# A change to a kernel

A Trainium2 kernel in Tile. Each change is traced through the code before it is run; then its result is given, and at the end why.

## The inputs

From the reference program:

~~~python
D_MODEL = 1024
BATCH = 1
SEQ = 512
DEPTH = 1
D_MIX = D_MODEL
HEAD_DIM = 64
ATTN_HEADS = (D_MIX // 2) // HEAD_DIM
ATTN_DIM = ATTN_HEADS * HEAD_DIM
CONV_DIM = D_MIX - ATTN_DIM
CONV_K = 3
IDX_HEADS = 8
IDX_DIM = 64
IDX_SCALE = (IDX_DIM ** -0.5) * (IDX_HEADS ** -0.5)
TOPK_KEYS_MAX = 256
QUERY_BLOCK = 128
ROPE_THETA = 500000.0
ROPE_DIM = HEAD_DIM // 4
N_EXPERTS = 64
TOP_K_EXPERTS = 8
EXPERT_DIM = 256
SHARED_DIM = 256
ROUTED_SCALE = 2.5
DISPATCH_BLOCK = 128
EPS = 1e-6
IN_SPLITS = (CONV_DIM, CONV_DIM, CONV_DIM, ATTN_DIM, ATTN_DIM, ATTN_DIM,
             IDX_HEADS * IDX_DIM, IDX_DIM, IDX_HEADS)
IN_COLS = sum(IN_SPLITS)
DEPTH_2 = 2
CHUNK = 64
Q_BLOCK = 128
N_MIXERS = 2
N_A = (DEPTH_2 + 1) // 2
N_B = DEPTH_2 // 2
MLA_HEADS = 8
MLA_NOPE = 128
MLA_ROPE = 64
MLA_V = 128
MLA_Q_RANK = 384
MLA_KV_RANK = 256
MLA_IN = MLA_Q_RANK + MLA_KV_RANK + MLA_ROPE
ROPE_THETA_2 = 10000.0
DIFF_HEADS = 8
DIFF_HEAD_DIM = 64
DIFF_V = 2 * DIFF_HEAD_DIM
def setup_inputs(seed=0):
    out = dict(first_inputs(seed))
    for name, value in second_inputs(seed + 1).items():
        if name != "x":
            out[name + "_2"] = value
    return out
def setup_inputs(seed=0):
    import zlib
    import numpy as np
    out = dict(_drawn_inputs(seed))
    spreads = {}
    factors = {'q_norm_g': 8.0,
     'k_norm_g': 8.0,
     'kidx_norm_g': 5.12,
     'mla_g_q_2': 8.0,
     'mla_g_kv_2': 8.0,
     'diff_lam_k1_2': 2.908,
     'diff_lam_q2_2': 56.472,
     'diff_lam_k2_2': 200.0,
     'diff_g_sub_2': 70.75}
    for name, (base, spread) in spreads.items():
        noise = np.random.default_rng([zlib.crc32(name.encode()), seed]).standard_normal(out[name].shape)
        drawn = base * np.exp(spread * noise) if base else spread * noise
        out[name] = __import__('jax').numpy.asarray(drawn.astype(out[name].dtype))
    for name, factor in factors.items():
        out[name] = (out[name] * factor).astype(out[name].dtype)
    return out
~~~

## The kernel

This version passes the check below. Parts that the changes do not touch are left out, as marked.

~~~python
import math
from contextlib import ExitStack, contextmanager
import numpy as np
import concourse.bass as bass
import concourse.tile as tile
from concourse import mybir
from concourse.bass import IndirectOffsetOnAxis
from concourse._compat import with_exitstack
F32 = mybir.dt.float32
F32R = mybir.dt.float32r
BF16 = mybir.dt.bfloat16
I32 = mybir.dt.int32
AF = mybir.ActivationFunctionType
OP = mybir.AluOpType
AX = mybir.AxisListType
PSUM = bass.MemoryType.PSUM
DRAM = bass.MemoryType.DRAM
S = 512
D = 1024
NT = 4
HEADS = 8
NE = 64
CAP = 128
DFF = 2816
ALPHA = 4.0 ** 0.25
LAMBDA_INIT = 0.8 - 0.6 * math.exp(-0.3)
NEG = -1e30
SLOTS = 22
FIX, PAIRS = 2, 16
# ... lines 30 to 39 stand in the diff
CONV_FIRST, FILL = 20, 1.2
def _consts():
    c = {}
    c["ident"] = np.eye(128, dtype=np.float32)
    half = 8
    inv = (np.float32(500000.0) ** (-np.arange(half, dtype=np.float32) / np.float32(half))).astype(np.float32)
    c["invf"] = np.ascontiguousarray(np.broadcast_to(inv, (128, half)))
    invm = (np.float32(10000.0) ** (-np.arange(0, 64, 2, dtype=np.float32) / np.float32(64))).astype(np.float32)
    ang = (np.arange(S, dtype=np.float32)[:, None] * invm[None, :]).astype(np.float32).astype(np.float64)
    cos = np.cos(ang).astype(np.float32)
    sin = np.sin(ang).astype(np.float32)
    tab = np.concatenate([cos, cos, -sin, sin], axis=1)
    c["rope_m"] = np.ascontiguousarray(tab.reshape(NT, 128, 128).transpose(1, 0, 2))
    q = np.arange(128)[:, None]
    j = np.arange(512)[None, :] - 384
    dist = -np.abs(q - j).astype(np.float32)
    chunk = (j // 64) <= (q // 64)
    c["alibi"] = np.where(chunk, dist, np.float32(NEG)).astype(np.float32)
    c["cmask"] = np.where(chunk[:, 384:], np.float32(0), np.float32(NEG)).astype(np.float32)
    c["causal"] = np.where(j[:, 384:] <= q, np.float32(0), np.float32(NEG)).astype(np.float32)
    return c
class _Stream:
    def __init__(self, k, jobs, raw=4, ahead=1):
        self.k, self.jobs = k, jobs
        self.raw, self.ahead = raw, ahead
        self.nd = self.ns = self.ng = 0
        self.rawt, self.hl = {}, {}
        self.order = False
    def _load(self):
        ap = self.jobs[self.nd][0]
        if callable(ap):
            ap = ap()
        t = self.k.slot(F32, "wraw")
        if isinstance(ap, list):
            n, vs = 0, []
            for x in ap:
                v, n = self._part(t, n, x)
                vs.append(v)
            self.rawt[self.nd] = (t, n, vs)
        else:
            v, n = self._part(t, 0, ap)
            self.rawt[self.nd] = (t, n, v)
        self.nd += 1
    def _part(self, t, o, ap):
        shp = list(ap.shape)
        n = 1
        for s in shp[1:]:
            n *= s
        v = t[:shp[0], o:o + n]
        if len(shp) == 3:
            v = v.rearrange("p (a b) -> p a b", b=shp[2])
        elif len(shp) == 4:
            v = v.rearrange("p (a b c) -> p a b c", b=shp[2], c=shp[3])
        if len(shp) == 4:
            for i in range(shp[1]):
                self.k.nc.sync.dma_start(out=v[:, i], in_=ap[:, i])
        else:
            self.k.nc.sync.dma_start(out=v, in_=ap)
        return v, o + n
    def _split(self):
        i = self.ns
        kind = self.jobs[i][1]
        if kind:
            t, n, v = self.rawt.pop(i)
            H, L = self.k.slot(F32R, "wh"), self.k.slot(F32R, "wl")
            self.k.split(H[:, :n], L[:, :n], t[:, :n], eng=self.k.nc.gpsimd if kind == "pool" else None)
            self.hl[i] = (H, L, n, v)
        self.ns += 1
    def pump(self, freed):
        while self.nd < len(self.jobs) and self.nd < freed + self.raw:
            if callable(self.jobs[self.nd][0]) and not self.order:
                break
            self._load()
    def more(self):
        if self.ns < len(self.jobs):
            if self.ns not in self.rawt:
                self.pump(self.ns)
            self._split()
            self.pump(self.ns)
    def get(self):
# ... lines 120 to 122 left out
        while self.ns < len(self.jobs) and self.ns <= i + self.ahead:
# ... lines 124 to 126 left out
        if not self.jobs[i][1]:
            t, n, v = self.rawt.pop(i)
            return v
        f = i + 1
        while f < self.ns and self.jobs[f][1]:
            f += 1
        self.pump(f)
        H, L, n, v = self.hl.pop(i)
# ... lines 135 to 137 left out
        for x in v:
            out.append(self._view(H, L, o, x))
# ... lines 140 to 154 left out
class _K:
    def __init__(self, ctx, tc, a, out):
        self.tc, self.nc, self.a, self.out = tc, tc.nc, a, out
        self.heap = ctx.enter_context(tc.tile_pool(name="heap", bufs=SLOTS))
        self.todo = []
# ... lines 160 to 168 left out
    def slot(self, dt=F32, name="s", shape=None):
        t = self.heap.tile([128, 2048], dt, name=name, tag="h")
        return t
    def ps(self):
        return self.psum.tile([128, 512], F32, name="b", tag="b")
    def sm(self, shape, name, dt=F32, bufs=None):
        return self.small.tile(shape, dt, name=name, bufs=bufs)
# ... lines 176 to 181 left out
    def split(self, H, L, x, scale=None, eng=None):
        nc = self.nc
        if scale is None:
            nc.scalar.activation(H, x, AF.Copy)
            (eng or nc.vector).tensor_tensor(out=L, in0=x, in1=H.bitcast(F32), op=OP.subtract)
        else:
            nc.scalar.activation(H, x, AF.Copy, scale=scale)
            nc.vector.scalar_tensor_tensor(L, x, scale, H.bitcast(F32), op0=OP.mult, op1=OP.subtract)
    def mm3(self, ps, s, m, start, stop):
        mm = self.nc.tensor.matmul
        mm(ps, s[0], m[1], start=start, stop=False)
        mm(ps, s[1], m[0], start=False, stop=False)
        mm(ps, s[0], m[0], start=False, stop=stop)
    def tr(self, ps, x):
        self.nc.tensor.transpose(ps, x, self.ident[:x.shape[0], :x.shape[0]])
    def rsqrt(self, v, n, scale, eps, name):
        V = self.nc.vector
        t = self.sm([128, n], "rs_t")
        V.tensor_scalar(t, v, scale, eps, OP.mult, OP.add)
# ... lines 201 to 225 left out
    def trs(self, H, L, srcs, scale=None):
        n = len(srcs)
        ps = self.ps()
        for i, s in enumerate(srcs):
# ... lines 230 to 234 left out
        self.split(H, L, v, scale)
    def tick(self):
        self.todo[:] = [g for g in self.todo if next(g, self) is not self]
    def drain(self):
        while self.todo:
            self.tick()
    def proj(self, hT, nk, tiles, n=512, hook=None, w=None):
        ps = [self.ps() for _ in range(NT)]
        for kc0 in tiles:
# ... lines 244 to 246 left out
            for kk in range(wH.shape[1]):
                kc = kc0 + kk
                xH, xL = hT(kc)
                for tt in range(NT):
                    q = slice(tt * 128, tt * 128 + 128)
                    self.mm3(ps[tt][:, :n], (xH[:, q], xL[:, q]), (wH[:, kk], wL[:, kk]), kc == 0, kc == nk - 1)
                self.tick()
        return ps
    def by_tile(self, part, done, early=()):
# ... lines 256 to 258 left out
        for tt in range(NT):
            pss = part(tt)
            step()
            if early and tt == NT - 1:
                early.pop(0)()
            gens.append(done(tt, *pss))
            next(gens[-1])
        while gens:
            step()
            if gens and early:
                early.pop(0)()
    def part(self, hT, ps, tt, ws):
        q = slice(tt * 128, tt * 128 + 128)
        ks = [(kc0 + kk, w[0][:, kk], w[1][:, kk]) for kc0, w in ws for kk in range(w[0].shape[1])]
        for i, (kc, wH, wL) in enumerate(ks):
# ... lines 274 to 276 left out
    def begin(self, xT):
        def f():
            self.head = []
            self.st.raw, self.st.ahead = 3, 0
            for _ in range(2):
                w, ps = self.st.get(), [self.ps() for _ in range(2)]
                self.cols(xT, w, ps, slice(0, 256))
                self.head.append((w, ps))
# ... lines 285 to 291 left out
    def begun(self, xT):
        w, ps = self.head.pop(0)
        self.cols(xT, w, ps, slice(256, 512))
        return ps
    def chunks(self, name, n):
        t = {}
        def f(kc, cnt=1):
            j = kc // 4
            if j not in t:
                t[j] = [self.slot(F32R, name + x).rearrange("p (a b) -> p a b", b=512) for x in "hl"]
# ... lines 302 to 316 left out
    def tok_tiles(self, name):
        t = [self.slot(F32, name) for _ in range(2)]
# ... lines 319 to 330 left out
    def plan_attn(self):
# ... lines 332 to 336 left out
        for i, w in enumerate(first):
# ... lines 338 to 345 left out
        V = self.nc.vector
# ... lines 347 to 350 left out
        V.tensor_tensor(out=A, in0=t[:, :, 0:16], in1=bc(cc), op=OP.mult)
        V.tensor_tensor(out=B[:, :, 0:8], in0=t[:, :, 8:16], in1=bc(ss[:, 0:8]), op=OP.mult)
        V.tensor_tensor(out=B[:, :, 8:16], in0=t[:, :, 0:8], in1=bc(ss[:, 8:16]), op=OP.mult)
        V.tensor_tensor(out=t[:, :, 0:16], in0=A, in1=B, op=OP.add)
    def rope_tables(self):
        nc, V = self.nc, self.nc.vector
# ... lines 357 to 363 left out
        V.tensor_tensor(out=ang, in0=pf[:, :, None].to_broadcast([128, NT, 8]),
                        in1=inv[:, None, :].to_broadcast([128, NT, 8]), op=OP.mult)
# ... lines 366 to 384 left out
        V.tensor_tensor(out=ra, in0=ra, in1=r, op=OP.max)
# ... lines 386 to 395 left out
    def heads_T(self, dst, ps, g=None, scale=None):
        nc, V = self.nc, self.nc.vector
# ... lines 398 to 405 left out
        def put(tt, t):
            H, L = dst(0, 4)
            q = slice(tt * 128, tt * 128 + 128)
            self.trs(H[:, :, q], L[:, :, q], [t[:, c * 128:c * 128 + 128] for c in range(4)], scale)
        for tt in range(NT):
# ... lines 411 to 417 left out
            else:
                nc.scalar.activation(t, ps[tt], AF.Copy)
# ... lines 420 to 427 left out
    def attn_block(self):
        nc, V, a, st = self.nc, self.nc.vector, self.a, self.st
        ccol = self.sm([128, 8], "ccol", bufs=1)
        nc.sync.dma_start(out=ccol, in_=a["c"][0].rearrange("(p k) -> p k", k=8))
        brow = self.slot(F32, "brow")
        nc.scalar.dma_start(out=brow[0:1, :], in_=a["b_ada"][:, 0:2048])
        st.raw, st.ahead = 2, 1
        st.pump(0)
        X = self.tok_tiles("x")
        xin = a["x"][0].rearrange("(t p) d -> p t d", p=128)
        for tt in range(NT):
            nc.sync.dma_start(out=X(tt), in_=xin[:, tt])
        g1 = self.slot(F32, "g1")
        self.row(g1[:, :1024], a["norm1_g"], 0, 1024)
        cs = self.sm([128, 8], "cs", bufs=1)
        nc.scalar.activation(cs, ccol, AF.Silu)
        cb = g1[:, 1024:].rearrange("p (k m) -> p k m", m=128)
        V.tensor_copy(cb, cs[:, :, None].to_broadcast([128, 8, 128]))
        ones = self.const.tile([128, 128], F32, name="ones_f")
        V.memset(ones, 1.0)
        self.moe_consts()
        st.raw = 6
        st.pump(0)
        ss = self.sm([128, NT], "ss1", bufs=1)
        junk = self.slot(F32, "junk")
        for tt in range(NT):
            nc.scalar.activation(junk[:, :1024], X(tt), AF.Square, accum_out=ss[:, tt:tt + 1])
        r1 = self.rsqrt(ss, NT, 1.0 / D, 1e-6, "r1")
        ab = self.slot(F32, "ab")
        A1, B1 = ab[:, :1024], ab[:, 1024:]
        hT = self.chunks("ht", 8)
        def ada(n):
            ps = self.ps()
            nc.tensor.matmul(ps, ones[0:1, :], brow[0:1, n * 512:n * 512 + 512], start=True, stop=False)
            for j in range(2):
                w = st.get()
                for kk in range(4):
                    kc = 4 * j + kk
                    nc.tensor.matmul(ps, cb[:, kc, :], w[:, kk, :], start=False, stop=kc == 7)
            c = slice((n % 2) * 512, (n % 2) * 512 + 512)
            if n < 2:
                V.tensor_copy(B1[:, c], ps)
                for tt in range(NT):
                    V.tensor_tensor(out=X(tt)[:, c], in0=X(tt)[:, c], in1=B1[:, c], op=OP.add)
                return
            V.scalar_tensor_tensor(A1[:, c], ps, 1.0, g1[:, c], op0=OP.add, op1=OP.mult)
            for tt in range(NT):
                x = X(tt)[:, c]
                V.scalar_tensor_tensor(x, x, r1[:, tt:tt + 1], A1[:, c], op0=OP.mult, op1=OP.mult)
        def turn(n):
            for tt in range(NT):
                H, L = hT(4 * n, 4)
                q = slice(tt * 128, tt * 128 + 128)
                self.trs(H[:, :, q], L[:, :, q],
                         [X(tt)[:, (4 * n + i) * 128:(4 * n + i) * 128 + 128] for i in range(4)])
        ada(2)
        ada(0)
        gain = {}
        for n in ("q_norm_g", "k_norm_g", "kidx_norm_g"):
            gain[n] = self.const.tile([128, 64], F32, name=n)
            self.row(gain[n], a[n], 0, 64)
        wa = st.get()
        ada(3)
        turn(0)
        psq = [self.ps() for _ in range(NT)]
        def first(w, ks):
            for kc in ks:
                xH, xL = hT(kc)
                for tt in range(NT):
                    q = slice(tt * 128, tt * 128 + 128)
                    self.mm3(psq[tt], (xH[:, q], xL[:, q]), (w[0][:, kc % 4], w[1][:, kc % 4]), kc == 0, kc == 7)
        self.rope_tables()
        first(wa, (0, 1))
        ada(1)
        first(wa, (2, 3))
        turn(1)
        caus = self.const.tile([128, 128], F32, name="caus")
        nc.scalar.dma_start(out=caus, in_=a["causal"])
        gcol = {}
        for n, sc in (("q_norm_g", 0.125), ("k_norm_g", 1.0)):
            gcol[n] = self.const.tile([128, 1], F32, name="c" + n)
            for p in (0, 64):
                nc.scalar.dma_start(out=gcol[n][p:p + 64], in_=a[n][0].rearrange("(d o) -> d o", o=1))
                V.memset(gcol[n][p:p + 16], 1.0)
            V.tensor_scalar(gcol[n], gcol[n], sc, None, OP.mult)
        rows = [self.slot(F32, f"row{i}") for i in range(2)]
# ... lines 514 to 525 stand in the diff
                V.tensor_tensor(out=r, in0=r, in1=self.gate2[:, (n - 8) * 512:(n - 8) * 512 + 512], op=OP.mult)
            else:
                V.tensor_tensor(out=r, in0=r, in1=ps, op=OP.add)
        fed, nf = [], [0]
        def ada_feed():
            fed.append([st.get() for _ in range(2)])
            nf[0] += 1
            if nf[0] == NR:
                self.row(self.gate2, a["norm2_g"], 0, 1024)
                self.row(self.A2, a["b_ada"], 4096, 1024)
            if nf[0] == NR + 1:
                self.row(rows[0], a["b_ada"], 2048, 2048)
            if nf[0] == NF:
                self.row(self.gate2, a["b_ada"], 5120, 1024)
# ... lines 540 to 577 stand in the diff
        wb = st.get()
        ada_feed()
        for kc in range(4, 8):
            first(wb, (kc,))
            next(aw)
        self.todo.append(self.heads_T(qiT, psq))
        wH, wL = st.get()
        ada_feed()
        psk = self.ps()
        for kc in range(8):
            self.mm3(psk[:72], (wH[:, kc], wL[:, kc]), hT(kc), kc == 0, kc == 7)
            if kc % 2:
                next(aw)
        kw = self.t2k()[:72]
        nc.scalar.activation(kw, psk[:72], AF.Copy)
        kwt = self.sm([128, NT, 72], "kwt", bufs=1)
        kiT = self.slot(F32R, "kit")
        kiH, kiL = kiT[:, 0:512], kiT[:, 512:1024]
        def ki_post():
            yield
            pst = self.ps()
            for tt in range(NT):
                self.tr(pst[:, tt * 72:tt * 72 + 72], kw[:, tt * 128:tt * 128 + 128])
            V.tensor_copy(kwt, pst[:, :NT * 72].rearrange("p (t n) -> p t n", n=72))
            sq = self.t2k()[:, :256].rearrange("p (t n) -> p t n", n=64)
            nc.scalar.activation(sq, kwt[:, :, 0:64], AF.Square)
            ssk = self.sm([128, NT], "ssk", bufs=1)
            V.tensor_reduce(ssk, sq, AX.X, OP.add)
            rk = self.rsqrt(ssk, NT, 1.0 / 64, 1e-6, "rk")
            kd = self.t2k().rearrange("p (t n) -> p t n", n=128)
            for tt in range(NT):
                V.scalar_tensor_tensor(kd[:, tt, 0:64], kwt[:, tt, 0:64], rk[:, tt:tt + 1], gain["kidx_norm_g"],
                                       op0=OP.mult, op1=OP.mult)
                self.rope_p(kd[:, tt:tt + 1, 0:64], self.rc[:, tt], self.rs[:, tt])
                V.tensor_copy(kd[:, tt, 64:128], kd[:, tt, 0:64])
            yield
            yield
            self.trs(kiH.rearrange("p (a b) -> p a b", b=128), kiL.rearrange("p (a b) -> p a b", b=128),
                     [kd[:, tt] for tt in range(NT)])
            yield self
        self.todo.append(ki_post())
        bias = self.const.tile([128, 1280], F32R, name="selbias")
        boff = [0, 128, 384, 768]
        isc = float(np.float32(64 ** -0.5 * 8 ** -0.5))
        wk = self.slot(F32, "work")
        work = lambda qt: wk[:, (qt - 1) * 512:(qt - 1) * 512 + (qt + 1) * 128]
        def scores():
            for qt in (3, 2, 1):
                nk = (qt + 1) * 128
                w = work(qt)
                q = slice(qt * 128, qt * 128 + 128)
                for h in range(HEADS):
                    r0 = (h % 2) * 64
                    ps = self.ps()
                    QH, QL = qiT(h // 2)
                    self.mm3(ps[:, :nk], (QH[r0:r0 + 64, q], QL[r0:r0 + 64, q]),
                             (kiH[r0:r0 + 64, :nk], kiL[r0:r0 + 64, :nk]), True, True)
                    r = self.t2k()
                    nc.scalar.activation(r[:, :nk], ps[:, :nk], AF.Relu)
                    wi = kwt[:, qt, 64 + h:65 + h]
                    if h == 0:
                        V.tensor_scalar(w, r[:, :nk], wi, None, OP.mult)
                    else:
                        V.scalar_tensor_tensor(w, r[:, :nk], wi, w, op0=OP.mult, op1=OP.add)
                    if h % 4 == 3 and (qt > 1 or h < 7):
                        yield
                    if h == 7 and qt == 3:
                        for _ in range(TP):
                            yield
                V.tensor_scalar(w, w, isc, None, OP.mult)
                V.tensor_tensor(out=w[:, nk - 128:], in0=w[:, nk - 128:], in1=caus, op=OP.add)
        def topk():
            for _ in range(TK):
                yield
            V.tensor_copy(bias[:, 0:128], caus)
            yield from scores()
            for it in range(16):
                m8 = [self.sm([128, 8], "m8", bufs=6) for _ in range(3)]
                for qt in (3, 2, 1):
                    V.max(m8[qt - 1], work(qt))
                if it % 2 and TY[0]:
                    yield
                for qt in (3, 2, 1):
                    V.match_replace(work(qt), m8[qt - 1], work(qt), -3e38)
                if it % 2 or TY[1]:
                    yield
            for qt in (1, 2, 3):
                V.tensor_scalar(bias[:, boff[qt]:boff[qt] + (qt + 1) * 128], work(qt), -1e38, NEG, OP.is_gt, OP.mult)
            yield self
        self.todo += [topk(), aw]
        kT = self.chunks("kt", 4)
        qT = self.chunks("qt", 4)
        self.todo.insert(0, self.heads_T(kT, self.proj(hT, 8, (0, 4), hook=ada_feed), gain["k_norm_g"], gcol["k_norm_g"]))
        st.raw = RQ
        self.todo.insert(0, self.heads_T(qT, self.proj(hT, 8, (0, 4), hook=ada_feed), gain["q_norm_g"], gcol["q_norm_g"]))
        st.raw = RV
        vt = self.chunks("v", 4)
        ps = self.proj(hT, 8, (0, 4), hook=ada_feed)
        for tt in range(NT):
            self.split(*vt(tt), ps[tt])
        mixc = self.chunks("mixc", 4)
        cw = self.sm([128, 3, 4], "cw", bufs=1)
        for k in range(3):
            nc.scalar.dma_start(out=cw[:, k], in_=a["conv_w"][0, k].rearrange("(c p) -> p c", p=128))
        def conv():
            ws = []
            for c in range(4):
                w = lambda k: cw[:, k, c:c + 1]
                for i in range(3):
                    ws = ws or st.get()
                    wH, wL = ws.pop(0)
                    ps = self.ps()
                    for kc in range(8):
                        self.mm3(ps, (wH[:, kc], wL[:, kc]), hT(kc), kc == 0, kc == 7)
                        if kc % 2:
                            yield
                    if i == 0:
                        u, y = self.t2k(), self.t2k()
                        nc.scalar.activation(u, ps, AF.Copy)
                    elif i == 1:
                        V.tensor_tensor(out=u, in0=u, in1=ps, op=OP.mult)
                        V.tensor_scalar(y, u, w(2), None, OP.mult)
                        V.scalar_tensor_tensor(y[:, 1:], u[:, :511], w(1), y[:, 1:], op0=OP.mult, op1=OP.add)
                        V.scalar_tensor_tensor(y[:, 2:], u[:, :510], w(0), y[:, 2:], op0=OP.mult, op1=OP.add)
                    else:
                        V.tensor_tensor(out=y, in0=y, in1=ps, op=OP.mult)
                        self.split(*mixc(c), y, eng=nc.gpsimd)
        cv = conv()
        for i in range(CONV_FIRST):
            next(cv)
# ... lines 708 to 715 stand in the diff
        def logits(h, qt):
            nk = (qt + 1) * 128
            q = slice(qt * 128, qt * 128 + 128)
            ps = self.ps()
            nc.tensor.matmul(ps[:, :nk], self.ident_r, bias[:, boff[qt]:boff[qt] + nk], start=True, stop=False)
            (QH, QL), (KH, KL), r = qT(h // 2), kT(h // 2), kh(h)
            self.mm3(ps[:, :nk], (QH[r, q], QL[r, q]), (KH[r, :nk], KL[r, :nk]), False, True)
            return ps
        def value(h, pT):
            po = self.ps()
            hc = slice(h * 64, h * 64 + 64)
            for kb in range(NT):
                VH, VL = vt(kb)
                self.mm3(po[:64, kb * 128:], (VH[:, hc], VL[:, hc]),
                         (pT[0][:, kb, kb * 128:], pT[1][:, kb, kb * 128:]), kb == 0, kb == NT - 1)
            H, L = mixa(h // 2)
            self.split(H[kh(h)], L[kh(h)], po[:64])
        Y = None
        def fill():
            nonlocal Y
            yield from cv
            self.moe_pads()
            Y = self.tok_tiles("x1")
            for tt in range(NT):
                nc.sync.dma_start(out=Y(tt), in_=xin[:, tt])
            st.raw, st.ahead = 3, 1
            yield from self.out_head(mixc, add)
        def add(tt, ps, n):
            c = slice(n * 512, n * 512 + 512)
            t = self.t2k()
            V.tensor_tensor(out=t, in0=ps, in1=self.gate1[:, c], op=OP.mult)
            (V if n or last else nc.gpsimd).tensor_tensor(out=Y(tt)[:, c], in0=Y(tt)[:, c], in1=t, op=OP.add)
        last = False
        self.attend(range(HEADS), logits, value, fill(), FILL, 3)
        st.raw, st.ahead = 3, 1
        h2T = self.chunks("h2t", 8)
        h2d = self.dram.tile([S, D], F32, name="h2d")
        x1d = self.dram.tile([S, D], F32, name="x1d")
        hs = self.tok_tiles("junk")
        def done(tt, *pss):
            nonlocal last
            last = tt == NT - 1
            for n in range(2):
                add(tt, pss[n], n)
            nc.scalar.dma_start(out=x1d[tt * 128:tt * 128 + 128], in_=Y(tt))
            yield
            s = self.sm([128, 1], "ss2")
            h = hs(tt)
            nc.scalar.activation(h, Y(tt), AF.Square, accum_out=s)
            r = self.rsqrt(s, 1, 1.0 / D, 1e-6, "r2")
            V.scalar_tensor_tensor(h, Y(tt), r, self.A2, op0=OP.mult, op1=OP.mult)
            V.tensor_tensor(out=h, in0=h, in1=self.B2, op=OP.add)
            nc.scalar.dma_start(out=h2d[tt * 128:tt * 128 + 128], in_=h)
            yield
            self.to_T1(lambda _: h, h2T, tt)
            yield self
        ws = [st.get() for _ in range(2)]
        st.more()
        self.by_tile(lambda tt: [self.part(mixa, self.ps(), tt, [(0, w)]) for w in ws], done, self.moe_begin(h2T))
        return h2T, h2d, x1d
    def out_head(self, mix, add):
        for n in range(2):
            w = self.st.get()
            for tt in range(NT):
                ps = self.ps()
                q = slice(tt * 128, tt * 128 + 128)
                for kc in range(4):
                    xH, xL = mix(kc)
                    self.mm3(ps, (xH[:, q], xL[:, q]), (w[0][:, kc], w[1][:, kc]), kc == 0, kc == 3)
                    if kc == 1:
                        yield
                add(tt, ps, n)
                yield
    def place(self, pT, qt, p):
        q = slice(qt * 128, qt * 128 + 128)
        pH, pL = pT
        if qt == 0:
            self.trs(pH[:, 0, q], pL[:, 0, q], [p[:, 0:128]])
        else:
            self.trs(pH[:, 0:qt + 1, q], pL[:, 0:qt + 1, q],
                     [p[:, kb * 128:kb * 128 + 128] for kb in range(qt + 1)])
    def pipeline(self, items, stages, fill=None, n=0, ready=None):
        due = 0
        for s in range(len(items) + max(d for _, d in stages)):
            while ready and s < len(items) and not ready(*items[s]):
# ... lines 801 to 805 left out
            while due >= 1:
# ... lines 807 to 812 left out
        nc, V = self.nc, self.nc.vector
# ... lines 814 to 816 left out
        sm = self.sm([128, 1], "sum", bufs=6)
        nc.scalar.activation(p[:, :nk], ps[:, :nk], AF.Exp, bias=nm, accum_out=sm)
        return p, sm
    def attend(self, heads, logits, value, fill=None, n=0, bufs=3, ready=None):
        V = self.nc.vector
# ... lines 822 to 824 left out
        def B(h, qt):
            pr[h, qt] = self.soft_exp(lg.pop((h, qt)), (qt + 1) * 128, "p", bufs)
# ... lines 827 to 832 left out
        def E(h, qt):
            if qt == 0:
                pT[h] = [self.slot(F32R, x).rearrange("p (a b) -> p a b", b=512) for x in ("pth", "ptl")]
            self.place(pT[h], qt, pr.pop((h, qt))[0])
        def F(h, qt):
            if qt == NT - 1:
                value(h, pT.pop(h))
# ... lines 840 to 846 left out
    def moe_units(self):
# ... lines 848 to 853 left out
        for i, x in enumerate(two):
            rest.insert(5 + i * 12, x)
        return u + rest + one[-2:]
    def moe_ops(self):
        ops, q = [], []
        for u, (ranks, _) in enumerate(self.moe_units()):
            for m in range(len(ranks)):
                ops.append(("up", u, m))
                if q:
                    ops.append(q.pop(0))
            q += [("down", u, m) for m in range(len(ranks))]
        return ops + q
    def plan_moe(self):
# ... lines 867 to 882 left out
        for i, (op, u, m) in enumerate(ops):
            r = units[u][0][m]
            if op == "up":
                kind = "pool" if i < 2 else True
                j += [(weight("w1", 8, r), kind), (weight("w3", 8, r), kind)]
                if i == 1:
                    j.append((kp(a["ws2"][0], 2), "pool"))
            else:
                j.append((weight("w2", 2, r), "pool" if i < len(ops) - 4 else True))
        return j
    def moe_begin(self, hT):
# ... lines 894 to 900 left out
        def g():
            for w in self.st.get():
                self.head.append((w, 128, self.ps()))
                self.moe_cols(hT, len(self.head) - 1, q)
        return f, g
    def moe_consts(self):
        nc, V, a, P = self.nc, self.nc.vector, self.a, self.outer
# ... lines 908 to 916 left out
        self.before = P.tile([128, 128], BF16, name="before")
# ... lines 918 to 920 left out
        self.ones = P.tile([128, 128], BF16, name="ones")
        V.memset(self.ones, 1.0)
# ... lines 923 to 943 left out
        nc, V = self.nc, self.nc.vector
# ... lines 945 to 949 left out
        w, n, ps = self.head[i]
        for kc in ks:
            xH, xL = hT(kc)
            self.mm3(ps[:n, q], (w[0][:, kc], w[1][:, kc]), (xH[:, q], xL[:, q]), kc == 0, kc == 7)
    def moe_block(self, hT, h2d, x1d):
        nc, V, a, st = self.nc, self.nc.vector, self.a, self.st
# ... lines 956 to 959 left out
        blocks = [(ranks, b, rows) for ranks, nb in units for b, rows in enumerate(nb)]
        NB = len(blocks)
        iota_b, pid, before, ident_b, ones = self.iota_b, self.pid, self.before, self.ident_b, self.ones
        rb, tie, evb, slot_row, idc = self.rb, self.tie, self.evb, self.slot_row, self.idc
        ms = self.slot(F32, "ms")
# ... lines 965 to 967 left out
        nc.scalar.activation(rt, self.head[0][2][:NE], AF.Copy)
# ... lines 969 to 1006 left out
        def table_mask(i):
            ranks, b, _ = blocks[i]
            r, n = ranks[0], len(ranks)
            P = masks[i] = self.small.tile([128, NT, 128], BF16, name="P", bufs=2)
# ... lines 1011 to 1036 left out
        def gate_step(i, ps):
            lo, _ = cut(i)
            P = masks.pop(i)
# ... lines 1040 to 1045 left out
        def gate_end(i, ps):
# ... lines 1047 to 1052 left out
            while x < hi:
                y = x
                while y < hi and len(blocks[y][0]) == len(blocks[x][0]):
# ... lines 1056 to 1061 left out
        def table_upto(n):
            while nt[0] < min(n, NB):
# ... lines 1064 to 1074 left out
        def gather_upto(n):
            while ng[0] < min(n, NB):
# ... lines 1077 to 1083 left out
        def route():
# ... lines 1085 to 1099 left out
            for tt in range(NT):
                nc.tensor.matmul(psc[:NE, 0:NE], ones[:, :NE], Mb[:, tt], start=tt == 0, stop=tt == NT - 1)
            for tt in range(NT):
                nc.tensor.matmul(psc[:NE, NE:NE + 2], Mb[:, tt], ones[:, 0:2], start=tt == 0, stop=tt == NT - 1)
# ... lines 1104 to 1113 left out
            nc.scalar.activation(MT, psm[:NE], AF.Copy)
# ... lines 1115 to 1126 left out
            for tt in range(NT):
                o = psp[:, tt * NE:tt * NE + NE]
                for t2 in range(tt + 1):
                    nc.tensor.matmul(o, before if t2 == tt else ones, Mp[:, t2], start=t2 == 0, stop=t2 == tt)
# ... lines 1131 to 1151 left out
            gT = self.slot(F32R, "gt")[:NE]
# ... lines 1153 to 1168 left out
        def shared():
# ... lines 1170 to 1174 left out
            t = self.slot(F32R, "sht")
# ... lines 1176 to 1190 left out
        def shared_down():
            wH, wL = st.get()
            sT = self.shT
            sh = self.slot(F32, "sh")
# ... lines 1195 to 1210 left out
        for j, n in enumerate(route()):
# ... lines 1212 to 1218 left out
        def xpose(x):
            t = self.slot(F32R, "xet")
# ... lines 1221 to 1241 left out
        def down(aT, w, gate, o, rows):
            for n in range(2):
# ... lines 1244 to 1247 left out
                if n:
                    nc.scalar.activation(o[rows, c], ps[rows], AF.Copy, scale=gate[rows])
# ... lines 1250 to 1252 left out
        for _, nb in units:
            first.append(first[-1] + len(nb))
# ... lines 1255 to 1262 left out
        def acts():
            for u, m, pss in pend_act:
# ... lines 1265 to 1270 left out
                if m + 1 == len(ranks):
                    aTs[u] = [act_t(sg) for sg in sgs.pop(u)]
            pend_act.clear()
        def overflow():
# ... lines 1275 to 1277 left out
            for tt in range(NT):
                nc.tensor.matmul(psq[:NE, 0:2], Mp[:, tt], ones[:, 0:2], start=tt == 0, stop=tt == NT - 1)
# ... lines 1280 to 1297 left out
            nc.tensor.matmul(psf[:, NB4:2 * NB4], ones[:NE, :], flb, start=True, stop=True)
# ... lines 1299 to 1307 left out
            tmp = self.slot(F32, "ms")[:NE].bitcast(BF16)
            oh = tmp[:, 0:NB4 * W].rearrange("p (a b) -> p a b", b=W)
            col = tmp[:, 1024:1024 + (NB4 + 2) * 128].rearrange("p (a b) -> p a b", b=128)
            V.tensor_copy(col[:, 0], cn[:, 2:3].to_broadcast([NE, 128]))
            V.tensor_copy(col[:, 1], pid[:NE].to_broadcast([NE, 128]))
            for b in range(NB4):
                V.tensor_scalar(oh[:, b], iota_b[:NE, :W], pl[:, b:b + 1], None, OP.is_equal)
                V.tensor_copy(col[:, 2 + b], base[:, b:b + 1].to_broadcast([NE, 128]))
            for i in range(3):
                for b in range(NB4):
                    nc.tensor.matmul(lst[:, i * W:i * W + W], col[:, i if i < 2 else 2 + b], oh[:, b],
# ... lines 1319 to 1328 left out
        for i, (op, u, m) in enumerate(ops):
# ... lines 1330 to 1342 left out
            if op == "up":
# ... lines 1344 to 1356 left out
                pend_act.append((u, m, pss))
# ... lines 1358 to 1360 left out
            else:
# ... lines 1362 to 1365 left out
                if m == 0:
                    outs[u] = []
                    for _ in nb:
                        if not half:
                            t = self.slot(F32, "eo")
                            half.extend([t[:, 1024:], t[:, :1024]])
                        outs[u].append(half.pop())
                for b, n in enumerate(nb):
# ... lines 1374 to 1379 left out
        with self.tc.For_i(0, nreg) as _:
            ereg = nc.sync.value_load(li[0:1, 0:1], min_val=0, max_val=NE - 1)
            wt = []
            for nm, k in (("w1", 8), ("w3", 8), ("w2", 2)):
                wv = self.slot(F32, "ov_" + nm)
                src = a[nm][0, bass.ds(ereg, 1)].rearrange("e (p k) n -> p (e k) n", k=k)
                nc.sync.dma_start(out=wv.rearrange("p (k n) -> p k n", k=k), in_=src)
                wt.append(wv)
# ... lines 1388 to 1402 left out
            P = self.small.tile([128, NT, 128], BF16, name="P", bufs=2)
# ... lines 1404 to 1418 left out
            H, L = self.slot(F32R, "wh"), self.slot(F32R, "wl")
# ... lines 1420 to 1447 left out
    def ln_rows(self, g, b, l):
        t = self.slot(F32, "lnrow")
# ... lines 1450 to 1457 left out
        V = self.nc.vector
# ... lines 1459 to 1462 left out
        V.scalar_tensor_tensor(y, y, r, b, op0=OP.mult, op1=OP.add)
    def ln_done(self, X, rows, add, out):
# ... lines 1465 to 1469 left out
        def f(tt, *pss):
            for i, ps in enumerate(pss):
# ... lines 1472 to 1486 left out
        V = self.nc.vector
# ... lines 1488 to 1491 left out
    def out_proj(self, mix, X, rows, out, early):
        V = self.nc.vector
# ... lines 1494 to 1497 left out
        ws = [self.st.get() for _ in range(2)]
        self.by_tile(lambda tt: [self.part(mix, self.ps(), tt, [(4, w)]) for w in ws], done, [early] if early else ())
    def rope_f(self, t, tab):
        V = self.nc.vector
# ... lines 1502 to 1504 left out
        V.tensor_tensor(out=A[:, :, 0:32], in0=t[:, :, 32:64], in1=bc(tab[:, 64:96]), op=OP.mult)
        V.tensor_tensor(out=A[:, :, 32:64], in0=t[:, :, 0:32], in1=bc(tab[:, 96:128]), op=OP.mult)
        V.tensor_tensor(out=t, in0=t, in1=bc(tab[:, 0:64]), op=OP.mult)
        V.tensor_tensor(out=t, in0=t, in1=A, op=OP.add)
    def plan_mla(self):
# ... lines 1510 to 1514 left out
        j.append((uq[:, :, :, 128:192], True))
        for i in range(4):
            hs = slice(2 * i, 2 * i + 2)
            j.append(([uq[:, :, hs, 0:128], uk[:, :, hs, :]], "pool"))
        return j + self.plan_sq(a["mla_w_o_2"][0])
    def mla_consts(self):
        nc, a = self.nc, self.a
        gq = self.slot(F32, "gq")
# ... lines 1523 to 1529 left out
    def mla_block(self, prep, xT, xd, out, early):
        nc, V, a, st = self.nc, self.nc.vector, self.a, self.st
# ... lines 1532 to 1535 left out
        ck = self.slot(F32R, "ck").rearrange("p (a b) -> p a b", b=512)
        def cT(kc, cnt=1):
# ... lines 1538 to 1542 left out
        scale = 192.0 ** -0.5
        wa, wb, wc = st.get(), st.get(), st.get()
        def compress(tt, ps, ps2):
            sv = self.sm([128, 4], "mla_sv")
            for i, src in enumerate((ps[:, 0:384], ps[:, 384:512], ps2[:, 0:128])):
# ... lines 1548 to 1568 left out
        for tt in range(NT):
# ... lines 1570 to 1584 left out
            self.todo.append(compress(tt, ps, ps2))
# ... lines 1586 to 1589 left out
        def project(hp):
            qd, kd, vd = [self.slot(F32R, n) for n in ("qd", "kd", "vd")]
            wq, wk = st.get()
            for j in range(2):
# ... lines 1594 to 1596 left out
                self.split(qd[:, j * 512:j * 512 + 512], qd[:, 1024 + j * 512:1536 + j * 512], p, scale)
# ... lines 1598 to 1615 left out
        def rotate(tt, ps):
            t = self.t2k()
            nc.scalar.activation(t, ps, AF.Copy)
# ... lines 1619 to 1623 left out
            self.trs(H[:, :, q], L[:, :, q], [t[:, c * 128:c * 128 + 128] for c in range(4)], scale)
            yield self
        for tt in range(NT):
# ... lines 1627 to 1632 left out
            self.todo.append(rotate(tt, ps))
# ... lines 1634 to 1660 left out
        def fill():
# ... lines 1662 to 1664 left out
            X.append(self.reload(xd))
# ... lines 1666 to 1673 left out
    def plan_ffn(self, l):
# ... lines 1675 to 1677 left out
        for f0, f1 in ((0, 6), (6, 11)):
            for f in range(f0, f1):
                for o in (0, DFF):
                    j.append((gu[:, :, o + f * 256:o + f * 256 + 256], "pool" if f == 0 else True))
            for n in range(2):
                for k in range(2 * f0, 2 * f1, 4):
                    j.append((dn[:, k:min(k + 4, 2 * f1), n * 512:n * 512 + 512], "pool" if f0 and n else True))
        return j
    def ffn_block(self, l, X, xT, out, early):
        nc, V, a, st = self.nc, self.nc.vector, self.a, self.st
# ... lines 1688 to 1690 left out
        for half, (f0, f1) in enumerate(((0, 6), (6, 11))):
# ... lines 1692 to 1699 left out
            for f in range(f1 - f0):
                gs = []
                for i in range(2):
# ... lines 1703 to 1706 left out
                    for j in range(2):
                        if len(pss) == j:
# ... lines 1709 to 1712 left out
                            pss.append(ps)
                        if i == 0:
                            sg = self.t2k()
                            nc.scalar.activation(sg, pss[j], AF.Silu)
                            gs.append(sg)
# ... lines 1718 to 1728 left out
            else:
# ... lines 1730 to 1733 left out
                ws = [(kc, st.get()) for kc in ks[:-1]]
                st.ahead = 1
                ws.append((ks[-1], st.get()))
                self.by_tile(lambda tt: [self.part(aT, self.ps(), tt, ws)], done, [early] if early else ())
# ... lines 1738 to 1743 left out
    def diff_block(self, xT, xd, out, early):
        nc, V, a, st = self.nc, self.nc.vector, self.a, self.st
        st.raw, st.ahead = 3, 1
        st.more()
        dc = self.slot(F32, "dc")
        nc.scalar.dma_start(out=dc[:, 0:512], in_=a["alibi"])
        for i, n in enumerate(("diff_lam_q1_2", "diff_lam_k1_2", "diff_lam_q2_2", "diff_lam_k2_2")):
# ... lines 1751 to 1754 left out
        dr = self.slot(F32R, "dr")
# ... lines 1756 to 1767 left out
        V.tensor_tensor(out=nl, in0=lam[:, 1:2], in1=lam[:, 0:1], op=OP.subtract)
# ... lines 1769 to 1771 left out
        def project(hp):
            qd, kd, vd = [self.slot(F32R, n) for n in ("qd", "kd", "vd")]
# ... lines 1774 to 1799 left out
        def A(h, qt):
# ... lines 1801 to 1804 left out
            for m in range(2):
# ... lines 1806 to 1810 left out
                lg[h, qt].append(p)
# ... lines 1812 to 1823 left out
        def E(h, qt):
            p0 = pr.pop((h, qt))[0][0]
# ... lines 1826 to 1832 left out
        def F(h, qt):
            vd = cur[h // 2][2]
            t = pT.pop((h, qt))
# ... lines 1836 to 1855 left out
        def I(h, qt):
            if qt == NT - 1:
                t = acc.pop(h)
# ... lines 1859 to 1864 left out
        def fill():
            for hp in range(1, 4):
                yield from project(hp)
            X.append(self.reload(xd))
# ... lines 1869 to 1919 left out
~~~

## The check

Each version is built for the chip and then run in the instruction-level simulator with its race detector on. The run must end, and the outputs must be finite and agree with the reference within bounds. A version can fail by a data race, a semaphore race, a deadlock, NaN or inf, wrong values, a read of memory that it has not written, or a refusal by the build. The simulator fills memory that was never written with NaN and refuses most reads of bytes that still belong to an earlier tile. Tile gives a tile its slot at its first write; tiles of one tag take their slots in the order in which the code first writes them, while other ready work may be reordered; a deadlock over slots is found when the kernel is built.

## Change 1, to the kernel above

~~~diff
--- before.py
+++ after.py
@@ -30,10 +30,9 @@
 CAPS = ((2, 128), (5, 192), (16, 128), (24, 96), (32, 80), (50, 64), (64, 48))
 LR=8; LA=2; MOE_RAW=7
 MORE=(5,6)
-NR=3; RQ=3; RV=2
+NR=1; RQ=3; RV=2
 NF=7
 BU=1
-ADA='aaaaaaaa'
 TC=3; TY=(1, 0, 0)
 TP=4
 TK=6
@@ -514,12 +513,8 @@
         self.gate1, self.B2 = rows[0][:, :1024], rows[0][:, 1024:]
         self.A2, self.gate2 = rows[1][:, :1024], rows[1][:, 1024:]
         todo = [8, 9, 6, 7, 4, 5, 10, 11]
-        wait = []
-        def ada_sum():
-            n, t = wait.pop(0)
-            ps = self.ps()
+        def ada_row(n, ps):
             c = slice((n % 4) * 512, (n % 4) * 512 + 512)
-            nc.tensor.matmul(ps, ones, t, start=True, stop=True)
             r = rows[(n - 4) // 4][:, c]
             if n in (8, 9):
                 V.scalar_tensor_tensor(r, ps, 1.0, r, op0=OP.add, op1=OP.add)
@@ -540,38 +535,18 @@
             for _ in range(BU):
                 next(aw)
         def ada_work():
-            for i, n in enumerate(todo):
+            for n in todo:
                 while not fed:
                     yield
                 ws = fed.pop(0)
-                if len(wait) > 1:
-                    ada_sum()
-                t = self.sm([128, 512], "p", bufs=3)
-                col = lambda j, kk: cs[:, 4 * j + kk:4 * j + kk + 1]
-                if ADA[i] == "d":
-                    for j in range(2):
-                        for kk in range(4):
-                            x, c = ws[j][:, kk], col(j, kk)
-                            if j + kk:
-                                V.scalar_tensor_tensor(t, x, c, t, op0=OP.mult, op1=OP.add)
-                            else:
-                                V.tensor_scalar(t, x, c, None, OP.mult)
-                            if kk % 2:
-                                yield
-                else:
-                    ts = self.slot(F32, "adap")
-                    for j in range(2):
-                        for kk in range(4):
-                            x = ts[:, kk * 512:kk * 512 + 512]
-                            if ADA[i] == "p" or ADA[i] == "h" and kk % 2:
-                                nc.gpsimd.tensor_scalar(x, ws[j][:, kk], col(j, kk), None, OP.mult)
-                            else:
-                                nc.scalar.activation(x, ws[j][:, kk], AF.Copy, scale=col(j, kk))
-                            if j + kk:
-                                nc.gpsimd.tensor_tensor(out=t, in0=x if j or kk > 1 else ts[:, :512], in1=t if j or kk > 1 else x, op=OP.add)
-                            if kk % 2:
-                                yield
-                wait.append((n, t))
+                ps = self.ps()
+                for j in range(2):
+                    for kk in range(4):
+                        kc = 4 * j + kk
+                        nc.tensor.matmul(ps, cb[:, kc, :], ws[j][:, kk, :], start=kc == 0, stop=kc == 7)
+                        if kk % 2:
+                            yield
+                ada_row(n, ps)
             yield self
         aw = ada_work()
         qiT = self.chunks("qit", 4)
@@ -708,8 +683,6 @@
             if i % 4 < TC:
                 self.tick()
         self.drain()
-        while wait:
-            ada_sum()
         st.raw, st.ahead = 2, 1
         mixa = qT
         kh = lambda h: slice((h % 2) * 64, (h % 2) * 64 + 64)
~~~

### Trace

1. The hunks in order.
- Hunk 1: `NR` goes from 3 to 1, which moves the loads of `norm2_g` into `self.gate2`, `b_ada[4096:5120]` into `self.A2` and `b_ada[2048:4096]` into `rows[0]`. `ADA` is removed.
- Hunk 2: `wait` and `ada_sum` go. `ada_row(n, ps)` takes its PSUM tile as an argument, and the matmul with `ones` goes.
- Hunk 3: `ada_work` replaces the ScalarE/GpSimd scaling and summing with eight matmuls of `cb[:, kc, :]` and `ws[j][:, kk, :]` into one tile of tag "b". The tiles `t` (tag "p") and "adap" (tag "h") go. `cb`, a view of the heap slot `g1`, gains late readers.
- Hunk 4: the final `while wait: ada_sum()` after `self.drain()` goes.

2. Is the sum the same? Before: `t[p, n]` was the sum over kc of `cs[p, kc] * ws[j][p, kk, n]` with kc = 4j+kk, and `ones` summed over partitions. After: `out[m, n]` is the sum over p and kc of `cb[p, kc, m] * w[p, kc, n]`, and `cb[p, k, m] = cs[p, k]` from `V.tensor_copy(cb, cs[:, :, None].to_broadcast([128, 8, 128]))`. Both give the same value on all 128 partitions.

3. Operands. `cb` is F32 in SBUF, [128, 128] per kc. `ws[j][:, kk]` was read as a plain [128, 512] access before, so these jobs are unsplit F32 views. The output is 512 fp32 columns, one bank, the limit the Trainium skill page "PSUM — Partial Sum Buffer" gives for one matmul. kc = 0 has `start` true and kc = 7 has `stop` true. `ps` is its own tile, so other groups issued between yields start in other banks. The group stays intact.

4. Is `cb` still valid? It is written once, before `ada(2)`. No printed line writes `g1[:, 1024:]` again. The tile is released only after its last accessor, now the last matmul of n = 11.

5. Why does `NR` move? `ada_row(8, ps)` reads `r = rows[1][:, 0:512]` (A2) and `self.gate2[:, 0:512]`, and now runs directly after item 0. Before, it ran at the start of item 2. The loads must therefore come earlier in program order.

6. Calls of `next(aw)` by hand, with `BU=1`. Each item yields four times (kc = 1, 3, 5, 7). `ada_row` runs on the resume after the fourth yield.
- Feed 1 (after `wb = st.get()`): `nf[0] == NR` loads gate2 and A2, then call 1 covers n=8, kc 0-1.
- `for kc in range(4, 8)`: calls 2-4 finish the matmuls. Call 5 runs `ada_row(8)` after its loads, then yields on the empty `fed`.
- Feed 2: `NR + 1 = 2` loads `rows[0]`. Call 6 starts n=9.
- The `psk` loop: calls 7-9 finish n=9, and call 10 runs `ada_row(9)`.
- n = 6, 7, 4, 5 read `rows[0]`, loaded at feed 2, before any of them pops its weights.
Every first read has its writer ahead of it.

7. The reload of `gate2` at `NF=7`. `ada_row(9)` reads the `norm2_g` values at call 10, long before feed 7. n=10 is item 6, whose weights are appended in feed 7, and the load in that feed precedes `next(aw)`. For n=10, c = 1024:1536 of `rows[1]`, which is `gate2[:, 0:512]`; n=11 takes the other half. The bias is in place before each add.

8. Are all eight rows finished without the final loop? Feeds: two direct, then three `proj` calls with two entries in `tiles` each; the hook call sits in omitted lines 244-246. Eight feeds match the eight entries of `todo`. `yield self` comes only after `ada_row(11)`, and `self.drain()` ticks until then, so `gate1`, `A2`, `B2` are complete before `attend`. The yield count per item is four in both versions, so the pacing of `tick` is unchanged.

9. PSUM pressure. The new `ps` now lives across yields instead of for one matmul. The pool size for tag "b" is in omitted lines 160-168; eight banks exist. Item 0: four `psq` tiles plus `ps` make 5. Item 1: `psq` not yet evacuated in program order, since `heads_T(qiT, psq)` only sits in `todo`, plus `psk` and `ps` make 6. At the start of `proj` for kT, four more tiles are first written while `psq` (4) may still be unread in program order. `psk` was read by the ScalarE copy and n=9's tile by `ada_row(9)`, so those are free.

10. Follow that point. If the hook fires before the kk loop, call 11 writes `ps` of n=6 first: 4 `psq` + 1. Then kc=0 of `proj` writes `ps[0..3]`, 9 tiles in all, before the first `self.tick()`. The earlier version issued `ada_sum` at this same spot (`len(wait) > 1` at item 2), but its tile was read at once by VectorE and freed, leaving 8. Now the tile of n=6 is held until its matmuls kc 2-7 and `ada_row(6)`, which follow later ticks.

11. Is that a cycle? The ninth tile, `ps[3]`, needs one release. `psq[0]` is released by the evacuation in `heads_T`, `nc.scalar.activation(t, ps[tt], AF.Copy)`, which depends on finished matmuls and an SBUF tile `t`, not on a new PSUM tile for tt=0. ScalarE has its own queue, so it can run it first. That frees a bank. Where `t` comes from is in omitted lines 411-417. For qT and v, five long-lived tiles leave three banks for `trs` and `scores`, whose tiles are read immediately. The previous `proj`'s four tiles again drain through ScalarE or VectorE.

12. Heap slots, tag "h", 22 slots. `g1` now lives until n=11, one slot more through the three projections. Against that, "adap" took one slot per item over the same span, and `rows` get their slots two feeds earlier (feeds 1 and 2 instead of 3 and 4). The raw weight slots are freed by TensorE reads instead of ScalarE reads. At feeds 1-2 the extra is up to `g1` plus two `rows` less "adap", before kT, qT and v chunks exist; later the balance is about even. The full count cannot be formed from the printed lines.

13. Removed waits. The dependencies of `t` and `ts` vanish with those tiles. VectorE's read of `ps` and the DMA loads of `rows` are ordered by Tile through tile access history.

14. Weighing. Values, operands and first writes all close. The one open risk is a slot deadlock at build, from the longer-lived PSUM tile or `g1`; it is possible, and no cycle follows from the printed lines. The riskiest new access is `ada_row(8, ps)` reading A2 and `gate2` at call 5, closed by `if nf[0] == NR:` with `NR=1`. The forecast is a pass.

Verdict before the run: it passes the check (chance of passing: 71 in 100).

### Result

The version passed the check. It also gave the right result on a Trainium2 chip.

## Why change 1 passed

A near version read memory that it had not written, or went out of bounds:

~~~text
RuntimeError: Attempt to read data for sbuf tensor row1_417 (id: 77) accessed memory that's potentially conflicting with
  - wraw_195 (line 169, id: 44)
~~~

From that version to this one:

~~~diff
--- before.py
+++ after.py
@@ -31,5 +31,5 @@
 LR=8; LA=2; MOE_RAW=7
 MORE=(5,6)
-NR=3; RQ=3; RV=2
+NR=1; RQ=3; RV=2
 NF=7
 BU=1
~~~

The change makes `ada_row(n, ps)` run straight after each item's eight matmuls, where `ada_sum` ran two items later. With `BU=1`, item n = 8 takes four calls of `next(aw)`, and the fifth, the last of `for kc in range(4, 8)`, runs `V.scalar_tensor_tensor(r, ps, 1.0, r, op0=OP.add, op1=OP.add)` with `r = rows[1][:, 0:512]`, then reads `self.gate2`. Only one `ada_feed` has run by then.

The rule comes from the code and the check: a tile's bytes need a writer ahead of their first read in program order. `NR=1` keeps it: `if nf[0] == NR:` loads `self.gate2` and `self.A2` in the first feed, before that feed's `next(aw)`. `NR + 1` loads `rows[0]` in the second feed, ahead of `ada_row(6)`.

The near version kept `NR=3`, so the loads of `self.gate2` and `self.A2` came in the third feed, after `ada_row(8)` and `ada_row(9)`. The message names `row1_417`, the tile `rows[1]`, read while its bytes still belonged to `wraw_195`, an earlier weight tile of the same tag "h". The reader is likely that `scalar_tensor_tensor`; the message does not name it. On a chip the sum would take stale weights in place of `b_ada`, and the load in the third feed would then overwrite it (not run).

In the original kernel `NR=3` was safe because `if len(wait) > 1:` delayed the first `ada_sum()` to the third feed.

The trace in hindsight. Steps 5 and 6 decided it: call 5 runs `ada_row(8)`, and the load at `nf[0] == NR` precedes it only with `NR=1`. Recounted: four yields per item, call 10 for `ada_row(9)`, columns 1024:1536 of `rows[1]` for n = 10, eight feeds, 4 + 1 + 4 = 9 PSUM tiles.



Step 3 inferred the unsplit weights from their earlier use. Steps 8 to 11 rested on left-out lines (hook call, pool size, `heads_T`), and step 11 guessed at the schedule. Step 12 formed no total. The build succeeded, which settles the doubt of steps 9 to 12 over a slot deadlock.

To carry over. When a change removes a delay so that a consumer in a generator runs earlier, count the `next` calls to its first read and check that the counter-gated load of each tile it reads, an in-place operand included, comes before that point in program order.
